# A change to a kernel

A Trainium2 kernel in raw Bass. Each change is traced through the code before it is run; then its result is given, and at the end why.

## The inputs

From the reference program:

~~~python
D_MODEL = 1024
BATCH = 1
SEQ = 256
DEPTH = 2
CHUNK = 64
N_MIXERS = 2
POOL_WINDOWS = (2, 4, 8, 16)
POOL_GROUPS = len(POOL_WINDOWS)
POOL_GW = D_MODEL // POOL_GROUPS
N_HEADS = 16
HEAD_DIM = D_MODEL // N_HEADS
LEFT_CHUNKS = 8
BAND_CHUNKS = LEFT_CHUNKS + 1
BAND = BAND_CHUNKS * CHUNK
REL_CLIP = 256
D_FF = 2816
CONV_W = 3
N_A = (DEPTH + 1) // 2
N_B = DEPTH // 2
EPS = 1e-6
DEPTH_2 = 1
RET_HEADS = 8
RET_DK = 64
RET_DV = 128
RET_CHUNK = 128
ROPE_BASE = 10000.0
SB_HEADS = 8
SB_DH = 64
SB_BLOCK = 128
PEER_HEADS = 8
N_KEYS = 128
N_EXPERTS = N_KEYS * N_KEYS
PEER_TOPK = 16
PEER_DKEY = 256
PEER_CHUNK = 128
RET_QK = RET_HEADS * RET_DK
RET_V = RET_HEADS * RET_DV
SB_W = SB_HEADS * SB_DH
IN_SIZES = (RET_QK, RET_QK, RET_V, RET_V, SB_W, SB_W, SB_W, D_MODEL, D_MODEL)
IN_WIDTH = sum(IN_SIZES)
_drawn_inputs = setup_inputs
def setup_inputs(seed=0):
    out = dict(first_inputs(seed))
    for name, value in second_inputs(seed + 1).items():
        if name != "x":
            out[name + "_2"] = value
    return out
def setup_inputs(seed=0):
    import zlib
    import numpy as np
    out = dict(_drawn_inputs(seed))
    spreads = {}
    factors = {'attn_q_norm': 8.0,
     'attn_k_norm': 8.0,
     'attn_rel_bias': 3.495,
     'ffn_conv_b': 3.16,
     'norm_attn_2': 3.824,
     'ret_q_norm_2': 7.126,
     'ret_k_norm_2': 7.228,
     'ret_group_norm_2': 20.917,
     'sb_q_norm_2': 32.76,
     'sb_k_norm_2': 30.467,
     'norm_ffn_2': 28.128}
    for name, (base, spread) in spreads.items():
        noise = np.random.default_rng([zlib.crc32(name.encode()), seed]).standard_normal(out[name].shape)
        drawn = base * np.exp(spread * noise) if base else spread * noise
        out[name] = __import__('jax').numpy.asarray(drawn.astype(out[name].dtype))
    for name, factor in factors.items():
        out[name] = (out[name] * factor).astype(out[name].dtype)
    return out
~~~

## The kernel

This version passes the check below. Parts that the changes do not touch are left out, as marked.

~~~python
import math
from contextlib import ExitStack
import numpy as np
import concourse.bass as bass
from concourse import mybir
F = mybir.dt.float32
R = mybir.dt.float32r
U32 = mybir.dt.uint32
B16 = mybir.dt.bfloat16
ALU = mybir.AluOpType
ACT = mybir.ActivationFunctionType
AX = mybir.AxisListType.X
T = 256
D = 1024
KD = D // 128
FF = 2816
JF = FF // 128
EPS = 1e-6
NRAW = 4
# ... lines 20 to 69 left out
    return names
ORDER = _order()
N_BLOCKS = len(ORDER)
AT = {name: b for b, name in enumerate(ORDER)}
# ... lines 74 to 87 stand in the diff
    _made[low_on_pool(_b)] += 1
    LOW.append((low_on_pool(_b), _made[low_on_pool(_b)]))
ATT_BANK = [4 + n % 3 for n in range(16)]
SQK_BANK = [4, 5, 6, 4, 5, 6, 4, 5]
RQK_BANK = [5, 6, 4, 5, 6, 4, 5, 6]
SCO_BANK = [(2, 3), (0, 1)] * 4
PTR_BANK = [(2, 3), (0, 1)] * 3 + [(2, 3), (5, 6)]
PV_BANK = [0, 1, 0, 1, 4, 7, 5, 6]
Z_BANK = [(2, 3), (0, 1)] * 2
ZV_BANK = [0, 1, 2, 3]
# ... lines 98 to 115 stand in the diff
    return 2 * h + i + 1 if h < 8 else 16 + (h - 8) + 1
def c128(i):
    return slice(128 * i, 128 * i + 128)
# ... lines 119 to 125 stand in the diff
        def sb(name, shape, dt=F, where=None):
            return (where or ctx).enter_context(nc.sbuf_tensor(name, shape, dt))
        def sem(name):
            return ctx.enter_context(nc.semaphore(name))
        XT = sb("XT", [128, KD, T])
        HH, HL = sb("HH", [128, KD, T], R), sb("HL", [128, KD, T], R)
        GH, GL = sb("GH", [128, 2, T], R), sb("GL", [128, 2, T], R)
        RAW = sb("RAW", [128, NRAW, BLK])
        WH, WL = sb("WH", [128, NSPLIT, BLK], R), sb("WL", [128, NSPLIT, BLK], R)
        PAR, COM = sb("PAR", [128, NPAR]), sb("COM", [128, NCOMMON])
        NHALF, ONEC = sb("NHALF", [128, 2, 8]), sb("ONEC", [128, 1])
        RN = sb("RN", [128, T])
        SM = [sb(f"SM{i}", [128, 2]) for i in range(3)]
        bank = [ctx.enter_context(nc.psum_tensor(f"ps{i}", [128, 512], F)) for i in range(8)]
        IDENT, ONE = COM[:, 0:128], COM[:, 128:129]
# ... lines 141 to 149 left out
        SQN = sb("SQN", [128, KD, T], F, early)
        PAD = T + 16
        with ExitStack() as ph:
            INV = sb("INV", [128, 64], F, ph)
            H0 = sb("H0", [128, KD, PAD], F, ph)
            PA, PB = sb("PA", [128, KD, PAD], F, ph), sb("PB", [128, KD, PAD], F, ph)
            Y = sb("Y", [128, KD, T], F, ph)
# ... lines 157 to 159 left out
        with ExitStack() as ph:
            B = sb("B", [128, 16, 384], F, ph)
            BLK2, SEL2 = sb("BLK2", [128, 2], F, ph), sb("SEL2", [8, 512], F, ph)
            Q, K = sb("Q", [128, KD, T], F, ph), sb("K", [128, KD, T], F, ph)
            VN = sb("VN", [128, 2, D], F, ph)
            SS, PT = sb("SS", [128, 16, 384], F, ph), sb("PT", [128, 16, 384], F, ph)
            SQG = sb("SQG", [128, 4, T], F, ph)
            AH, AL = sb("AH", [128, KD, T], R, ph), sb("AL", [128, KD, T], R, ph)
# ... lines 168 to 170 left out
        with ExitStack() as ph:
# ... lines 172 to 178 left out
            RV, SV = sb("RV", [128, 2, D], F, ph), sb("SV", [128, 2, 512], F, ph)
            RG, GA, GB = (sb(n, [128, KD, T], F, ph) for n in ("RG", "GA", "GB"))
            SBH, SBL = sb("SBH", [128, 4, T], R, ph), sb("SBL", [128, 4, T], R, ph)
            RTH, RTL = sb("RTH", [128, KD, T], R, ph), sb("RTL", [128, KD, T], R, ph)
            ZS, LS, NS = (sb(n, [128, 2, 768], F, ph) for n in ("ZS", "LS", "NS"))
            SQM = sb("SQM", [128, 4, T], F, ph)
            RP = sb("RP", [128, 2, T], F, ph)
            MS = [[sb(f"MS{k}{i}", [128, 2, 8], F, ph) for i in range(3)] for k in range(2)]
            MT = [sb(f"MT{k}", [8, T], F, ph) for k in range(2)]
        early.close()
# ... lines 189 to 202 stand in the diff
            top -= m * n
            return BIG[:, top:top + m * n].rearrange("p (m n) -> p m n", n=n)
        KEY, QT = scratch(2, 128), scratch(16, T)
        SC = [scratch(16, 128), scratch(16, 128)]
# ... lines 207 to 210 left out
        CV = scratch(8, 16)
        CI, AB = scratch(8, 16).bitcast(U32), scratch(8, 16).bitcast(U32)
        AF, IF = scratch(8, 16), scratch(16, 16)
        CAND, OH = scratch(1, 2048)[:, 0, :], scratch(1, 2048)[:, 0, :]
# ... lines 215 to 221 stand in the diff
        d_dec = [sem(f"d_dec{i}") for i in range(4)]
        d_par, d_con, d_inv, d_sel, d_mid, d_iota, d_key, d_out = (sem(n) for n in (
            "d_par", "d_con", "d_inv", "d_sel", "d_mid", "d_iota", "d_key", "d_out"))
        s_blk, s_hi, s_lo, s_lop = (sem(n) for n in ("s_blk", "s_hi", "s_lo", "s_lop"))
        s_x, s_hh, s_hl, s_sq, s_sum, s_n1, s_ms, s_pw, s_iv, s_bc, s_rn, s_acc = (sem(n) for n in (
            "s_x", "s_hh", "s_hl", "s_sq", "s_sum", "s_n1", "s_ms", "s_pw", "s_iv", "s_bc", "s_rn", "s_acc"))
        s_const, s_zero, s_h0, s_wp, s_wv, s_yt, s_ph, s_pl, s_bs, s_pm, s_py = (sem(n) for n in (
            "s_const", "s_zero", "s_h0", "s_wp", "s_wv", "s_yt", "s_ph", "s_pl", "s_bs", "s_pm", "s_py"))
        s_v0, s_a1, s_v1, s_cv, s_silu, s_srn, s_v3, s_gh, s_gl = (sem(n) for n in (
            "s_v0", "s_a1", "s_v1", "s_cv", "s_silu", "s_srn", "s_v3", "s_gh", "s_gl"))
        s_ev, s_evn, s_evsq, s_hsum, s_hms, s_hpow, s_hinv, s_htr, s_hrt, s_hsel, s_hfin = (sem(n) for n in (
            "s_ev", "s_evn", "s_evsq", "s_hsum", "s_hms", "s_hpow", "s_hinv", "s_htr", "s_hrt", "s_hsel", "s_hfin"))
        s_mb, s_sco, s_bia, s_max, s_neg, s_exp, s_rec, s_prob, s_ptr, s_pt, s_pv, s_ah, s_al = (sem(n) for n in (
            "s_mb", "s_sco", "s_bia", "s_max", "s_neg", "s_exp", "s_rec", "s_prob", "s_ptr", "s_pt", "s_pv", "s_ah", "s_al"))
        s_z, s_zc, s_zl, s_zn, s_zm, s_zs, s_zt, s_za, s_ze, s_zw, s_zv, s_sbh, s_sbl = (sem(n) for n in (
            "s_z", "s_zc", "s_zl", "s_zn", "s_zm", "s_zs", "s_zt", "s_za", "s_ze", "s_zw", "s_zv", "s_sbh", "s_sbl"))
# ... lines 238 to 247 stand in the diff
        def low(eng, b):
            eng.wait_ge(s_hi, b + 1)
            wh, wl = WH[:, b % NSPLIT, :], WL[:, b % NSPLIT, :]
            ins = eng.tensor_tensor(wl, RAW[:, b % NRAW, :], wh.bitcast(F), ALU.subtract)
            ins.then_inc(s_lop if LOW[b][0] else s_lo, 1)
        def sync_program(sp):
            for k in range(4):
                two = slice(2 * k, 2 * k + 2)
# ... lines 256 to 259 left out
            for b in range(N_BLOCKS):
# ... lines 261 to 282 left out
                if b == PQ + 6:
                    sp.wait_ge(s_n1, 6)
                    sp.dma_start(IOTA, con_at("iota")).then_inc(d_iota, 16)
# ... lines 286 to 288 left out
            for k in range(4):
                sp.wait_ge(s_xo, 2 * k + 2)
                sp.dma_start(out[:, 2 * k:2 * k + 2, :], XT[:, 2 * k:2 * k + 2, :]).then_inc(d_out, 16)
            sp.wait_ge(d_out, 64)
        def pool_program(pool):
# ... lines 294 to 302 left out
            def low_if_mine(b):
                if low_on_pool(b):
                    low(pool, b)
# ... lines 306 to 316 left out
            for step in range(4):
                sh, at = 1 << step, (2 << step) - 1
                dst = (PA, PB)[step % 2][:, 6:8, :]
                if step:
                    pool.wait_ge(s_wp, step)
                pool.tensor_tensor(dst[:, :, at:PAD], src[:, :, at:PAD], src[:, :, at - sh:PAD - sh], ALU.add).then_inc(s_wp, 1)
                src = dst
            power(1)
            def ffn(l):
                for j in range(JF):
                    q = JF * l + j
                    pool.wait_ge(s_silu, q + 1)
                    pool.tensor_tensor(FS[:, j % 2, :], FS[:, j % 2, :], RN[:, :], ALU.mult).then_inc(s_srn, 1)
            ffn(0)
            power(2)
            for n in range(3, 32):
# ... lines 333 to 337 left out
                low_if_mine(ATT + n + 2)
# ... lines 339 to 348 left out
            for n in range(3, 50):
                for c in (0, 1, 2) if n == 3 else (n - 1,):
# ... lines 351 to 354 left out
                    elif 12 <= c < 20:
# ... lines 356 to 360 left out
                if n >= 30 and (n - 30) % 5 == 0 and n <= 45:
                    retention_square((n - 30) // 5)
                if n >= 32 and (n - 32) % 5 == 0 and n <= 47:
# ... lines 364 to 380 stand in the diff
                if b >= NSPLIT:
                    act.wait_ge(s_blk, b - NSPLIT + 1)
                act.activation(WH[:, b % NSPLIT, :], RAW[:, b % NRAW, :], ACT.Copy).then_inc(s_hi, 1)
            def enter(r):
                b0 = ENTRY[r]
                for m in range(KD):
                    act.wait_ge(s_x, 8 * r - 8 + m + 1)
                    if r == 1 and m == 0:
                        act.wait_ge(s_blk, 2)
                    act.activation(HH[:, m, :], XT[:, m, :], ACT.Identity, scale=par_col(GAIN[r], m)).then_inc(s_hh, 1)
                act.wait_ge(s_n1, r)
                for m in range(KD):
# ... lines 393 to 396 left out
            for m in range(KD):
# ... lines 398 to 400 left out
            for g in range(4):
                act.wait_ge(s_yt, g + 1)
                act.activation(HH[:, 2 * g:2 * g + 2, :], Y[:, 2 * g:2 * g + 2, :], ACT.Copy).then_inc(s_ph, 1)
# ... lines 404 to 408 left out
            for m in range(KD):
                if m == 3 or m == 7:
                    act.wait_ge(s_blk, m // 4 + 1)
# ... lines 412 to 419 left out
            def ffn(l):
# ... lines 421 to 427 left out
                def product_high(j):
                    if j >= 2:
                        act.wait_ge(s_blk, AT[f"out{l}", j - 2] + 1)
# ... lines 431 to 450 left out
            def natural(dst, c, two, b):
                act.wait_ge(s_blk, b + 1)
# ... lines 453 to 522 left out
            for n in range(3, 72):
# ... lines 524 to 556 left out
                if n in RBR_SLOT:
                    m = RBR_SLOT[n]
                    if m >= 2:
                        act.wait_ge(s_blk, AT["wout", m - 2] + 1)
# ... lines 561 to 563 left out
            def scores_copied(q4):
                for t_ in range(2):
                    act.wait_ge(s_scm, 2 * q4 + t_ + 1)
                    act.activation(SC[t_][:, 4 * q4:4 * q4 + 4, :],
                                   bank[7 - t_][:, :].rearrange("p (a b) -> p a b", b=128), ACT.Copy).then_inc(s_sc, 1)
            def gates_exp(t_):
                act.wait_ge(s_gt, 3 * t_ + 1)
                act.activation(GT, GT, ACT.Exp).then_inc(s_gt, 1)
            def gelu(c):
                n = tokens_before(c)
                act.wait_ge(s_blk, UP + c + 1)
                src = bank[4 + (c + 1) % 2]
                if n == 0:
                    act.activation(BIG3[:, c, :], src[:, 0:T], ACT.Gelu_apprx_tanh).then_inc(s_gel, 1)
# ... lines 578 to 580 left out
                if tmg_of(c) >= 2:
                    act.wait_ge(s_tmg, tmg_of(c) - 1)
                act.activation(GT_[:, c % 2, 0:n], src[:, 0:n], ACT.Gelu_apprx_tanh).then_inc(s_gel, 1)
            def met(i, n):
                act.wait_ge(s_mm, i + 1)
                src = bank[7 - i % 2][:, :].rearrange("p (t c) -> p c t", t=4)
                act.activation(BIG3[:, n:128, 4 * i:4 * i + 4], src[:, n:128, :], ACT.Copy).then_inc(s_mc, 1)
            for l in range(3, 16):
# ... lines 589 to 596 stand in the diff
            scores_copied(3)
            for c in range(128):
                if c:
                    gelu(c - 1)
                    for i in range(meets_before(c - 1), meets_before(c)):
                        met(i, c)
                    high(UP + c + 2)
                if c in EXP_SLOT:
                    gates_exp(EXP_SLOT[c])
            gelu(127)
            for c in range(128):
                if c == 0:
                    act.wait_ge(s_tmg, tmg_of(127) + 1)
                if c >= 2:
                    act.wait_ge(s_blk, WP + c - 1)
                act.activation(GH[:, c % 2, :], BIG3[:, c, :], ACT.Copy).then_inc(s_gh, 1)
                if WP + c + 2 < N_BLOCKS:
                    high(WP + c + 2)
        def tensor_program(pe):
            def mm(o, l, r, start, stop):
                return pe.matmul(o, l, r, start=start, stop=stop, skip_group_check=True)
            def mm3(o, lh, ll, rh, rl, start, stop):
# ... lines 619 to 625 stand in the diff
                        pe.wait_ge(s_hl, per_k + k + 1)
                    c = slice(base + 128 * k, base + 128 * k + 128)
# ... lines 628 to 637 stand in the diff
                for m in range(KD):
                    if free is not None and m % 2 == 0:
                        free(m // 2)
                    ins = mm3(acc(m), wh[:, c128(m)], wl[:, c128(m)], hi, lo, first and m % 2 == 0, last)
                    if last and m in (1, 3, 5):
                        ins.then_inc(s_acc, 1)
                ins.then_inc(s_blk, 1)
            def natural(b, kb, two):
                wait_low(pe, b)
                wh, wl = WH[:, b % NSPLIT, :], WL[:, b % NSPLIT, :]
                for t_ in range(2):
                    for k2 in range(2):
                        k, c = 2 * kb + k2, slice(512 * k2, 512 * k2 + 512)
                        ins = mm3(bank[two[t_]][:, :], HH[:, k, c128(t_)], HL[:, k, c128(t_)], wh[:, c], wl[:, c],
                                  k == 0, k == KD - 1)
                ins.then_inc(s_blk, 1)
            def norm_sum(r, o):
                pe.wait_ge(s_sum, 7 * r + 7)
                mm(o[:, 0:1], SQN[:, 0, c128(0)], ONE, True, True)
                mm(o[:, 1:2], SQN[:, 0, c128(1)], ONE, True, True).then_inc(s_n1, 1)
            def norm_spread(r, o):
                pe.wait_ge(s_iv, 4 * r + 4)
                mm(o[:, c128(0)], SM[0][:, 0:1].to_broadcast([128, 128]), IDENT, True, True)
                mm(o[:, c128(1)], SM[0][:, 1:2].to_broadcast([128, 128]), IDENT, True, True).then_inc(s_bc, 1)
            def enter(r):
                b0 = ENTRY[r]
                b1, b2 = (bank[7], bank[7]) if r == 5 else (bank[0], bank[1])
                block(b0, bank[4][:, 0:T], per_k=8 * r - 8)
                block(b0 + 1, bank[5][:, 0:T])
                norm_sum(r, b1)
                block(b0 + 2, bank[6][:, 0:T])
# ... lines 669 to 672 left out
            for half in range(2):
                wait_low(pe, half)
                for g2 in range(2):
                    g = 2 * half + g2
                    pe.wait_ge(s_pl, g + 1)
                    for mo in range(2):
# ... lines 679 to 681 left out
                        for k in range(2):
                            c = slice(512 * g2 + 128 * mo + 256 * k, 512 * g2 + 128 * mo + 256 * k + 128)
                            ins = mm3(bank[4 + m % 4][:, 0:T], WH[:, half, c], WL[:, half, c], HH[:, 2 * g + k, :],
                                      HL[:, 2 * g + k, :], k == 0, k == 1)
                        ins.then_inc(s_blk if m in (3, 7) else s_pm, 1)
            enter(1)
            def ffn(l):
                base = JF * l
                def out_block(j):
                    pe.wait_ge(s_gl, base + j + 1)
                    accumulate(AT[f"out{l}", j], GH[:, j % 2, :], GL[:, j % 2, :], j == 0, j == JF - 1)
                for j in range(1, JF):
                    if j >= 2:
                        pe.wait_ge(s_v3, base + j - 1)
                    block(AT[f"val{l}", j], bank[5 + 2 * (j % 2)][:, 0:T])
                    if j < JF - 1:
                        pe.wait_ge(s_v0, base + j)
# ... lines 699 to 703 left out
            def head_sums(h, sqs, blk, taken):
# ... lines 705 to 708 left out
                for i, sq in enumerate(sqs):
                    for k in range(2):
                        o = 8 * k + cpc * i
                        ins = mm(bank[7][:, o:o + cpc], sq[:, c128(k)], blk, True, True)
                ins.then_inc(s_hsum, 1)
            def head_turn(h, small, w):
                pe.wait_ge(s_hinv, 4 * h + 4)
                for k in range(2):
                    ins = pe.transpose(bank[7][0:w, T + 128 * k:T + 128 * k + 128], small[0][:, k, 0:w], IDENT)
                ins.then_inc(s_htr, 1)
            def head_spread(h, rt, sel, w, two):
                pe.wait_ge(s_hrt, h + 1)
                for i in range(2 * len(two)):
                    ins = mm(bank[two[i // 2]][:, T * (i % 2):T * (i % 2) + T], sel[0:w, c128(i)], rt[0:w, :], True, True)
                    if i % 2:
                        ins.then_inc(s_hsel, 1)
# ... lines 725 to 734 left out
            def scores(m):
# ... lines 736 to 741 left out
                for a in range(2):
                    o, r = bank[SCO_BANK[m][a]], head_rows(a)
                    mm(o[:, 0:128], Q[r, m, 0:128], K[r, m, 0:128], True, True)
                    mm(o[:, 128:384], Q[r, m, 128:256], K[r, m, :], True, True).then_inc(s_sco, 1)
            def turn(m):
# ... lines 747 to 751 left out
                for a in range(2):
                    for i in range(3):
                        ins = pe.transpose(bank[PTR_BANK[m][a]][:, c128(i)], SS[:, 2 * m + a, c128(i)], IDENT)
                    ins.then_inc(s_ptr, 1)
            def values(m):
# ... lines 757 to 765 left out
                for a in range(2):
                    h, r = 2 * m + a, head_rows(a)
                    mm(o[r, 0:T], VN[:, 0, 64 * h:64 * h + 64], PT[:, h, 0:T], True, False)
                    ins = mm(o[r, 128:T], VN[:, 1, 64 * h:64 * h + 64], PT[:, h, T:384], False, True)
# ... lines 770 to 775 left out
            for n in range(3, 32):
                def half():
                    if 4 <= n <= 16 and n % 4 == 0:
                        attention_group(n // 4 - 1, 0)
                    if 6 <= n <= 18 and n % 4 == 2:
                        attention_group((n - 6) // 4, 2)
# ... lines 782 to 840 left out
            def stick_values(m):
# ... lines 842 to 845 left out
                for a in range(2):
                    h, r, l2 = 2 * m + a, head_rows(a), LS[:, m % 2, 384 * a:384 * a + 384]
                    mm(o[r, 0:T], SV[:, 0, 64 * h:64 * h + 64], l2[:, 0:T], True, False)
                    ins = mm(o[r, 128:T], SV[:, 1, 64 * h:64 * h + 64], l2[:, T:384], False, True)
# ... lines 850 to 863 left out
            def retention_values(m):
# ... lines 865 to 869 left out
                for a in range(2):
                    h, o, st = 2 * m + a, T * a, ZS[:, m % 2, 384 * a:384 * a + 384]
                    mm(bank[2][:, o:o + T], RV[:, 0, c128(h)], st[:, 0:T], True, False)
                    ins = mm(bank[2][:, o + 128:o + T], RV[:, 1, c128(h)], st[:, T:384], False, True)
                ins.then_inc(s_u2, 1)
            def retention_centre(m):
# ... lines 876 to 878 left out
                mm(bank[3][:, :], CEN[:, :], LS[:, m % 2, 0:512], True, True).then_inc(s_u3, 1)
# ... lines 880 to 888 left out
            for n in range(3, 72):
                def half():
                    if n in (4, 8, 16, 20):
                        mixer_group({4: 4, 8: 5, 16: 6, 20: 7}[n], 0)
                    if n in (6, 10, 18, 22):
                        mixer_group({6: 4, 10: 5, 18: 6, 22: 7}[n], 2)
# ... lines 895 to 924 left out
                elif n < 56:
# ... lines 926 to 928 left out
                    for g in range(2):
                        i = 24 + 2 * (n - 52) + g
                        pe.wait_ge(s_ev, 32 + i - 2)
                        project(b, bank[4 + i % 3][:, 0:T], SBH, SBL, 4, 512 * g).then_inc(s_blk if g else s_sbm, 1)
# ... lines 933 to 953 left out
                for m in range(4):
# ... lines 955 to 957 left out
                    elif u == 1:
                        retention_values(m)
                    elif u == 2:
                        retention_centre(m)
                    elif 4 <= u <= 6:
                        retention_group(m, u - 4)
            enter(5)
            for m in range(KD):
                ins = mm(acc(m), IDENT, XT[:, m, :], m % 2 == 0, False)
            ins.then_inc(s_xin, 1)
            def key_scores(q4):
                pe.wait_ge(d_key, 16)
                pe.wait_ge(s_qt, 4 * q4 + 4)
                for t_ in range(2):
                    if q4:
                        pe.wait_ge(s_sc, 2 * q4 - 1 + t_)
                    elif t_ == 0:
                        pe.wait_ge(s_rn, 5)
                    for l in range(4 * q4, 4 * q4 + 4):
                        ins = mm(bank[7 - t_][:, c128(l % 4)], QT[:, l, c128(t_)], KEY[:, l % 2, :], True, True)
                    ins.then_inc(s_scm, 1)
            def route_turn(t_):
                pe.wait_ge(s_gt, 3 * t_ + 3)
                pe.wait_ge(s_sc, 8)
# ... lines 982 to 1004 stand in the diff
                    pe.wait_ge(s_qt, 15 + c)
                else:
                    pe.wait_ge(s_gel, c - 1)
# ... lines 1008 to 1017 stand in the diff
        def vector_program(dve):
            def tt(o, a, b, op):
                return dve.tensor_tensor(o, a, b, op)
            def stt(o, a, s, b, op0, op1):
                return dve.scalar_tensor_tensor(out=o, in0=a, scalar=s, in1=b, op0=op0, op1=op1)
            def low_if_mine(b):
                if not low_on_pool(b):
                    low(dve, b)
            def squares_added(r):
                for m in range(1, KD):
# ... lines 1028 to 1044 left out
            def enter(r):
                b0 = ENTRY[r]
                def x_low(m):
                    dve.wait_ge(s_hh, 8 * r - 8 + m + 1)
                    stt(HL[:, m, :], XT[:, m, :], par_col(GAIN[r], m), HH[:, m, :].bitcast(F), ALU.mult,
                        ALU.subtract).then_inc(s_hl, 1)
                for m in range(KD):
                    if r >= 2:
                        if m == 6:
                            dve.wait_ge(s_blk, b0)
# ... lines 1055 to 1067 left out
                dve.tensor_copy(RN[:, :], (bank[7] if r == 5 else bank[1])[:, 0:T]).then_inc(s_rn, 1)
# ... lines 1069 to 1080 left out
            for g in range(3):
                two = slice(2 * g, 2 * g + 2)
                src = H0[:, two, :]
                for step in range(g + 1):
                    sh, at = 1 << step, (2 << step) - 1
# ... lines 1086 to 1090 left out
                    tt(dst[:, :, at:PAD], src[:, :, at:PAD], src[:, :, at - sh:PAD - sh], ALU.add).then_inc(s_wv, 1)
# ... lines 1092 to 1094 left out
            def pooled_low(g):
                two = slice(2 * g, 2 * g + 2)
                dve.wait_ge(s_ph, g + 1)
                tt(HL[:, two, :], Y[:, two, :], HH[:, two, :].bitcast(F), ALU.subtract).then_inc(s_pl, 1)
            dve.wait_ge(d_inv, 16)
            for g in range(4):
# ... lines 1101 to 1106 left out
                stt(Y[:, two, :], src[:, :, 16:PAD], 1.0 / w, H0[:, two, 16:PAD], ALU.mult, ALU.subtract).then_inc(s_wv, 1)
# ... lines 1108 to 1112 left out
                tt(Y[:, two, 0:w - 1], Y[:, two, 0:w - 1], H0[:, two, 16:15 + w], ALU.subtract).then_inc(s_yt, 1)
# ... lines 1114 to 1124 left out
            def ffn(l):
                base = JF * l
# ... lines 1127 to 1298 left out
            for n in range(3, 72):
# ... lines 1300 to 1304 left out
                for c in (0, 1, 2) if n == 3 else (n - 1,):
# ... lines 1306 to 1322 left out
                    elif n in RBR_SLOT:
                        m = RBR_SLOT[n]
                        r = RP[:, m % 2, :]
                        dve.wait_ge(s_blk, b + 1)
# ... lines 1327 to 1330 left out
                if n in RBR_SLOT:
                    m = RBR_SLOT[n]
                    dve.wait_ge(s_gh, 2 * JF + m + 1)
                    tt(GL[:, m % 2, :], RP[:, m % 2, :], GH[:, m % 2, :].bitcast(F), ALU.subtract).then_inc(s_gl, 1)
# ... lines 1335 to 1374 left out
            nr = 0
            def done(ins):
                nonlocal nr
                nr += 1
                ins.then_inc(s_route, 1)
            def top16(src, work, vals, idx):
                dve.wait_ge(s_route, nr)
                done(dve.max(vals[:, 0:8], src))
                dve.wait_ge(s_route, nr)
                done(dve.max_index(idx[:, 0:8], vals[:, 0:8], src))
                done(dve.match_replace(work, vals[:, 0:8], src, NEG))
                dve.wait_ge(s_route, nr)
                done(dve.max(vals[:, 8:16], work))
                dve.wait_ge(s_route, nr)
# ... lines 1389 to 1391 left out
            def keys_top(u):
                q4, t_, l = u // 8, u // 4 % 2, 4 * (u // 8) + u % 4
                dve.wait_ge(s_sc, 2 * q4 + t_ + 1)
                top16(SC[t_][:, l, :], S2[:, 0:128], TV[t_][:, l, :], TI[t_][:, l, :])
            def pairs_top(t_):
                tv = TV[t_].rearrange("p (h s) k -> p h s k", s=2)
                dve.wait_ge(s_route, nr)
                done(tt(SC4, bc(tv[:, :, 0, :], 3), bc(tv[:, :, 1, :], 2), ALU.add))
                for h in range(8):
                    top16(CAND[:, 256 * h:256 * h + 256], S2, CV[:, h, :], CI[:, h, :])
            def soft_start(t_):
                dve.wait_ge(s_route, nr)
                tt(GT, CV, CV[:, :, 0:1].to_broadcast([128, 8, 16]), ALU.subtract).then_inc(s_gt, 1)
            def choice(t_):
                done(dve.tensor_copy(IF, TI[t_]))
                ifh = IF.rearrange("p (h s) k -> p h s k", s=2)
                i16 = IOTA[:, 0:16].unsqueeze(1).unsqueeze(1).to_broadcast([128, 8, 16, 16])
                for side, dst in ((0, I1F), (1, I2F)):
                    dve.wait_ge(s_route, nr)
                    if side == 0:
                        done(dve.tensor_scalar(AB, CI, 4, None, ALU.logical_shift_right))
                    else:
                        done(dve.tensor_scalar(AB, CI, 15, None, ALU.bitwise_and))
                    dve.wait_ge(s_route, nr)
                    done(dve.tensor_copy(AF, AB))
                    dve.wait_ge(s_route, nr)
                    done(tt(OH4, bc(AF, 3), i16, ALU.is_equal))
                    dve.wait_ge(s_route, nr)
                    done(tt(OH4, OH4, bc(ifh[:, :, side, :], 2), ALU.mult))
                    dve.wait_ge(s_route, nr)
                    done(dve.tensor_reduce(dst, OH4, AX, ALU.add))
            def soft_end(t_):
                dve.wait_ge(s_gt, 3 * t_ + 2)
                done(dve.tensor_reduce(SMX, GT, AX, ALU.add))
                dve.wait_ge(s_route, nr)
                done(dve.reciprocal(SMX, SMX))
                dve.wait_ge(s_route, nr)
                tt(GT, GT, SMX.unsqueeze(2).to_broadcast([128, 8, 16]), ALU.mult).then_inc(s_gt, 1)
            def rows(t_):
                cols = c128(t_)
# ... lines 1432 to 1461 stand in the diff
                dve.wait_ge(s_bt, i + 1)
                dve.wait_ge(s_gel, n)
                tt(dst, dst, src[:, 0:n, :], ALU.mult).then_inc(s_mm, 1)
            def gated(c):
                n, g = tokens_before(c), tmg_of(c)
                if n:
                    dve.wait_ge(s_gel, c + 1)
                    dve.wait_ge(s_mc, meets_before(c))
                    dve.wait_ge(s_mm, meets_before(c))
                    tt(BIG3[:, c, 0:n], BIG3[:, c, 0:n], GT_[:, c % 2, 0:n], ALU.mult).then_inc(s_tmg, 1)
            dve.wait_ge(s_xin, 1)
# ... lines 1473 to 1479 stand in the diff
                    tt(QT[:, k, :], bank[6 if k == 2 else 4 if k == 0 else 5 if k == 1 else 4 + (k + 1) % 2][:, 0:T],
                       RN[:, :], ALU.mult).then_inc(s_qt, 1)
                low_if_mine(PQ + l + 2)
                if 5 <= l < 16:
                    keys_top(2 * (l - 5))
                    keys_top(2 * (l - 5) + 1)
            for m in range(KD):
                dve.wait_ge(s_hh, 40 + m + 1)
                tt(HL[:, m, :], XT[:, m, :], HH[:, m, :].bitcast(F), ALU.subtract).then_inc(s_hl, 1)
            for u in range(22, 32):
                keys_top(u)
            pairs_top(0)
            soft_start(0)
            choice(0)
            soft_end(0)
            pairs_top(1)
            rows(0)
            soft_start(1)
# ... lines 1498 to 1511 stand in the diff
                tt(GL[:, c % 2, :], BIG3[:, c, :], GH[:, c % 2, :].bitcast(F), ALU.subtract).then_inc(s_gl, 1)
                if WP + c + 2 < N_BLOCKS:
                    low_if_mine(WP + c + 2)
            for m in range(KD):
                if m == 6:
                    dve.wait_ge(s_blk, N_BLOCKS)
                elif m % 2 == 0:
                    dve.wait_ge(s_acc, 12 + m // 2 + 1)
                dve.tensor_copy(XT[:, m, :], acc(m)).then_inc(s_xo, 1)
        block = ctx.enter_context(nc.Block())
        block.sync(sync_program)
        block.gpsimd(pool_program)
        block.scalar(scalar_program)
        block.tensor(tensor_program)
        block.vector(vector_program)
# ... lines 1527 to 1560 left out
    for at, (name, idx) in enumerate(ORDER):
        w[at] = parts[name][idx]
    return w
def _params(i):
    def two(v):
        return np.concatenate([v, v]).reshape(128, 1)
    cols = [_vec(i["mix_norm"][0]), _vec(i["mix_norm"][1]), _vec(i["ffn_norm"][0]), _vec(i["ffn_norm"][1]),
# ... lines 1568 to 1573 left out
    return np.ascontiguousarray(np.concatenate(cols, axis=1))
def _relative(table):
    q = np.arange(128)[:, None]
    at = np.concatenate([256 + q - np.arange(128)[None, :], 384 + q - np.arange(T)[None, :]], axis=1)
# ... lines 1578 to 1633 left out
~~~

## The check

Each version is built for the chip and then run in the instruction-level simulator with its race detector on. The run must end, and the outputs must be finite and agree with the reference within bounds. A version can fail by a data race, a semaphore race, a deadlock, NaN or inf, wrong values, a read of memory that it has not written, or a refusal by the build. The simulator fills memory that was never written with NaN and refuses most reads of bytes that still belong to an earlier tile.

## Change 1, to the kernel above

~~~diff
--- before.py
+++ after.py
@@ -74,14 +74,14 @@
 ENTRY = [0, AT["gate0", 0], AT["qk", 0], AT["gate1", 0], AT["sqk", 0], AT["pq", 0]]
 GAIN = ["mix_norm0", "ffn_norm0", "mix_norm1", "ffn_norm1", "norm_attn_2", "norm_ffn_2"]
 ATT, MIX, PQ, UP, WP = AT["qk", 0], AT["sqk", 0], AT["pq", 0], AT["u", 0], AT["w", 0]
-FIRST_BATCH = 31
-NBATCH = T // 8
+NQUAD = T // 4
+ROUTED = 42
+QUAD = [ROUTED + 13 * i // 10 for i in range(NQUAD)]
+QUAD_AT = {c: i for i, c in enumerate(QUAD)}
 def low_on_pool(b):
     if ATT + 5 <= b < ENTRY[3]:
         return b % 3 == 0
-    if PQ + 5 <= b < UP + FIRST_BATCH + 2:
-        return True
-    return UP + FIRST_BATCH + 2 <= b < WP and b % 2 == 0
+    return PQ + 5 <= b < UP + ROUTED + 2
 LOW = []
 _made = [0, 0]
 for _b in range(N_BLOCKS):
@@ -98,18 +98,13 @@
 PV_SLOT = {22: 0, 23: 2, 25: 4, 26: 6}
 GATED_SLOT = {38: 0, 39: 1, 44: 2, 49: 3}
 RBR_SLOT = {57: 0, 58: 1, 60: 2, 62: 3, 64: 4, 66: 5, 68: 6, 70: 7}
-EXP_SLOT = {15: 0, 28: 1}
+EXP_SLOT = {21: 0, 38: 1}
 def tokens_before(c):
-    n = 0
-    for q in range(NBATCH):
-        for k in range(2):
-            if FIRST_BATCH + 3 * q + 2 + k <= c:
-                n = 8 * q + 4 * k + 4
-    return n
+    return 4 * meets_before(c)
 def tmg_of(c):
     return sum(tokens_before(k) > 0 for k in range(c))
 def meets_before(c):
-    return tokens_before(c) // 4
+    return sum(at + 2 <= c for at in QUAD)
 def head_fin(h, i):
     return 4 * h + i + 1 if h < 8 else 32 + 2 * (h - 8) + i + 1
 def head_sel(h, i):
@@ -119,7 +114,8 @@
 def head_rows(a):
     return slice(64 * a, 64 * a + 64)
 SPANS = ((0, 128), (128, 384))
-TURN_SLOT = {18: 0, 31: 1}
+TURN_SLOT = {27: 0, 42: 1}
+ROUTE_STEPS = 1 + 5 * 48 + 2 * (1 + 11 + 2 + 10)
 def build(nc, wall, par, con, xt, rel, keys, out):
     ctx = ExitStack()
     with ctx:
@@ -189,14 +185,13 @@
         with ExitStack() as ph:
             IOTA = sb("IOTA", [128, 128], F, ph)[:, :]
             BIG = sb("BIG", [128, 128 * T], F, ph)
-            RB = sb("RB", [128, 5, T], B16, ph)
-            IREP = sb("IREP", [128, 128, 8], B16, ph)
+            RB = sb("RB", [128, 5, T], F, ph)
+            IOTB = sb("IOTB", [128, 128], B16, ph)[:, :]
             GT_ = sb("GT_", [128, 2, T], F, ph)
-            OX = sb("OX", [128, 1024], B16, ph)
+            GB16 = sb("GB16", [128, 128], B16, ph)[:, :]
         BIG3 = BIG[:, :].rearrange("p (c t) -> p c t", t=T)
         XB = XT[:, :, :].rearrange("p k t -> p (k t)").bitcast(B16)
-        O1, O2, P1, P2 = (XB[:, 1024 * k:1024 * k + 1024].rearrange("p (i t) -> p i t", t=8) for k in range(4))
-        P3 = OX[:, :].rearrange("p (i t) -> p i t", t=8)
+        ONEH = XB.rearrange("p (s a t i) -> p s a t i", s=2, a=4, t=4)
         top = 128 * T
         def scratch(m, n):
             nonlocal top
@@ -215,7 +210,7 @@
         SMX = scratch(1, 8)[:, 0, :]
         SC4 = CAND.rearrange("p (h a b) -> p h a b", h=8, a=16)
         OH4 = OH.rearrange("p (h a b) -> p h a b", h=8, a=16)
-        assert top // T > FIRST_BATCH
+        assert top // T > ROUTED
         d_x = [sem(f"d_x{i}") for i in range(4)]
         d_raw = [sem(f"d_raw{i}") for i in range(NRAW)]
         d_rel = [sem(f"d_rel{i}") for i in range(4)]
@@ -238,10 +233,10 @@
         s_rot, s_rs, s_rc, s_rr, s_u1, s_ud, s_u2, s_uy, s_u3, s_uc, s_uq, s_ug, s_rth, s_rtl = (sem(n) for n in (
             "s_rot", "s_rs", "s_rc", "s_rr", "s_u1", "s_ud", "s_u2", "s_uy", "s_u3", "s_uc", "s_uq", "s_ug", "s_rth", "s_rtl"))
         s_rgs, s_gas, s_gbs, s_sbm, s_rp = (sem(n) for n in ("s_rgs", "s_gas", "s_gbs", "s_sbm", "s_rp"))
-        s_xin, s_xn, s_qt, s_scm, s_sc, s_route, s_gt, s_rtr = (sem(n) for n in (
-            "s_xin", "s_xn", "s_qt", "s_scm", "s_sc", "s_route", "s_gt", "s_rtr"))
-        s_oh, s_pd, s_pp, s_bt, s_mm, s_mc, s_gel, s_tmg, s_xo = (sem(n) for n in (
-            "s_oh", "s_pd", "s_pp", "s_bt", "s_mm", "s_mc", "s_gel", "s_tmg", "s_xo"))
+        s_xin, s_xn, s_qt, s_pqk, s_scm, s_sc, s_route, s_gt, s_rtr = (sem(n) for n in (
+            "s_xin", "s_xn", "s_qt", "s_pqk", "s_scm", "s_sc", "s_route", "s_gt", "s_rtr"))
+        s_pd, s_pp, s_bt, s_mm, s_mc, s_gel, s_tmg, s_xo = (sem(n) for n in (
+            "s_pd", "s_pp", "s_bt", "s_mm", "s_mc", "s_gel", "s_tmg", "s_xo"))
         def wait_low(eng, b):
             pool_made, n = LOW[b]
             eng.wait_ge(s_lop if pool_made else s_lo, n)
@@ -364,17 +359,20 @@
                     m = (n - 32) // 5
                     head_power(8 + m, MS[m % 2], 2)
             power(5)
-            def weighted(q):
-                pool.wait_ge(s_oh, 2 * q + 2)
-                if q:
-                    pool.wait_ge(s_bt, 2 * q)
-                pool.tensor_tensor(P3, O2, RB[:, 4, 8 * q:8 * q + 8].unsqueeze(1).to_broadcast([128, 128, 8]),
-                                   ALU.mult).then_inc(s_pp, 1)
+            def weighted(i):
+                if i >= 2:
+                    pool.wait_ge(s_bt, i - 1)
+                for t in range(4):
+                    j = 4 * i + t
+                    ins = pool.tensor_scalar(ONEH[:, i % 2, 3, t, :], IOTB, RB[:, 1, j:j + 1], RB[:, 4, j:j + 1],
+                                             ALU.is_equal, ALU.mult)
+                ins.then_inc(s_pp, 1)
             for b in range(PQ + 3, WP):
                 low_if_mine(b + 2)
-                c = b - UP
-                if c >= FIRST_BATCH and (c - FIRST_BATCH) % 3 == 0 and (c - FIRST_BATCH) // 3 < NBATCH:
-                    weighted((c - FIRST_BATCH) // 3)
+                if b == UP + ROUTED:
+                    pool.wait_ge(s_route, ROUTE_STEPS)
+                if b - UP in QUAD_AT:
+                    weighted(QUAD_AT[b - UP])
         def scalar_program(act):
             def high(b):
                 act.wait_ge(d_raw[b % NRAW], 16 * (b // NRAW + 1))
@@ -589,8 +587,8 @@
                 high(PQ + l + 2)
                 if l in (4, 8, 12):
                     scores_copied(l // 4 - 1)
-            act.wait_ge(s_blk, PQ + 16)
             for m in range(KD):
+                act.wait_ge(s_pqk, m + 1)
                 act.wait_ge(s_xn, m + 1)
                 act.activation(HH[:, m, :], XT[:, m, :], ACT.Copy).then_inc(s_hh, 1)
             high(UP + 2)
@@ -619,7 +617,7 @@
                 mm(o, lh, rh, start, False)
                 mm(o, lh, rl, False, False)
                 return mm(o, ll, rh, False, stop)
-            def project(b, o, hi, lo, nk=KD, base=0, per_k=None, half=None):
+            def project(b, o, hi, lo, nk=KD, base=0, per_k=None, half=None, done_k=None):
                 wh, wl = WH[:, b % NSPLIT, :], WL[:, b % NSPLIT, :]
                 for k in range(nk):
                     if per_k is not None:
@@ -628,10 +626,12 @@
                     ins = mm3(o, wh[:, c], wl[:, c], hi[:, k, :], lo[:, k, :], k == 0, k == nk - 1)
                     if k == 3 and half is not None:
                         half()
+                    if done_k is not None and k < nk - 1:
+                        ins.then_inc(done_k, 1)
                 return ins
-            def block(b, o, hi=HH, lo=HL, per_k=None, half=None):
+            def block(b, o, hi=HH, lo=HL, per_k=None, half=None, done_k=None):
                 wait_low(pe, b)
-                project(b, o, hi, lo, KD, 0, per_k, half).then_inc(s_blk, 1)
+                project(b, o, hi, lo, KD, 0, per_k, half, done_k).then_inc(s_blk, 1)
             def accumulate(b, hi, lo, first=False, last=False, free=None):
                 wait_low(pe, b)
                 wh, wl = WH[:, b % NSPLIT, :], WL[:, b % NSPLIT, :]
@@ -982,23 +982,23 @@
                 for i, src in enumerate((I1F, I2F, GT)):
                     ins = pe.transpose(bank[7][:, c128(i)], src.rearrange("p a b -> p (a b)"), IDENT)
                 ins.then_inc(s_rtr, 1)
-            def gate_matmuls(q, k):
-                i = 2 * q + k
-                o = bank[7 - k]
-                pe.wait_ge(s_pd, 2 * q + 2)
-                pe.wait_ge(s_pp, q + 1)
-                if q:
+            def gate_matmuls(i):
+                o = bank[7 - i % 2]
+                pe.wait_ge(s_pd, i + 1)
+                pe.wait_ge(s_pp, i + 1)
+                if i >= 2:
                     pe.wait_ge(s_mc, i - 1)
-                for t in range(4 * k, 4 * k + 4):
-                    for p, P in enumerate((P1, P2, P3)):
-                        ins = mm(o[:, c128(t % 4)], O1[:, :, t], P[:, :, t], p == 0 and t % 4 == 0, p == 2)
+                for t in range(4):
+                    for p in range(3):
+                        ins = mm(o[:, c128(t)], ONEH[:, i % 2, 0, t, :], ONEH[:, i % 2, p + 1, t, :], p == 0 and t == 0,
+                                 p == 2)
                 ins.then_inc(s_bt, 1)
             for l in range(3, 16):
                 def half():
                     if l in (4, 8, 12):
                         key_scores(l // 4 - 1)
                 pe.wait_ge(s_qt, l - 2 if l == 3 else 2 if l == 4 else l - 1)
-                block(PQ + l, bank[4 + (l + 1) % 2][:, 0:T], half=half)
+                block(PQ + l, bank[4 + (l + 1) % 2][:, 0:T], half=half, done_k=s_pqk if l == 15 else None)
             key_scores(3)
             for c in range(128):
                 if c < 2:
@@ -1008,10 +1008,8 @@
                 block(UP + c, bank[4 + (c + 1) % 2][:, 0:T], per_k=40 if c == 0 else None)
                 if c in TURN_SLOT:
                     route_turn(TURN_SLOT[c])
-                if c >= FIRST_BATCH + 1 and c - FIRST_BATCH - 1 < 3 * NBATCH:
-                    q, step = divmod(c - FIRST_BATCH - 1, 3)
-                    if step < 2:
-                        gate_matmuls(q, step)
+                if c - 1 in QUAD_AT:
+                    gate_matmuls(QUAD_AT[c - 1])
             for c in range(128):
                 pe.wait_ge(s_gl, 2 * JF + 8 + c + 1)
                 accumulate(WP + c, GH[:, c % 2, :], GL[:, c % 2, :], False, c == 127)
@@ -1432,30 +1430,29 @@
                 dve.wait_ge(s_rtr, t_ + 1)
                 done(dve.tensor_copy(RB[:, 0:2, cols], bank[7][:, 0:T].rearrange("p (a b) -> p a b", b=128)))
                 done(dve.tensor_copy(GT_[:, 0, cols], bank[7][:, T:384]))
+                for k in range(2):
+                    dve.wait_ge(s_route, nr)
+                    done(dve.tensor_copy(GB16, GT_[:, 0, cols]))
+                    dve.wait_ge(s_route, nr)
+                    done(dve.tensor_copy(RB[:, 2 + k, cols], GB16))
+                    dve.wait_ge(s_route, nr)
+                    done(tt(GT_[:, 0, cols], GT_[:, 0, cols], RB[:, 2 + k, cols], ALU.subtract))
                 dve.wait_ge(s_route, nr)
-                done(dve.tensor_copy(RB[:, 2, cols], GT_[:, 0, cols]))
+                done(dve.tensor_copy(GB16, GT_[:, 0, cols]))
                 dve.wait_ge(s_route, nr)
-                done(tt(GT_[:, 1, cols], GT_[:, 0, cols], RB[:, 2, cols], ALU.subtract))
-                dve.wait_ge(s_route, nr)
-                done(dve.tensor_copy(RB[:, 3, cols], GT_[:, 1, cols]))
-                dve.wait_ge(s_route, nr)
-                done(tt(GT_[:, 1, cols], GT_[:, 1, cols], RB[:, 3, cols], ALU.subtract))
-                dve.wait_ge(s_route, nr)
-                done(dve.tensor_copy(RB[:, 4, cols], GT_[:, 1, cols]))
-            def one_hots(q):
-                sl = slice(8 * q, 8 * q + 8)
-                def row(i):
-                    return RB[:, i, sl].unsqueeze(1).to_broadcast([128, 128, 8])
-                if q == 0:
+                done(dve.tensor_copy(RB[:, 4, cols], GB16))
+            def one_hots(i):
+                if i == 0:
                     dve.wait_ge(s_route, nr)
-                else:
-                    dve.wait_ge(s_bt, 2 * q)
-                    dve.wait_ge(s_pp, q)
-                tt(O2, row(1), IREP[:, :, :], ALU.is_equal).then_inc(s_oh, 1)
-                tt(O1, row(0), IREP[:, :, :], ALU.is_equal).then_inc(s_oh, 1)
-                dve.wait_ge(s_oh, 2 * q + 1)
-                tt(P1, O2, row(2), ALU.mult).then_inc(s_pd, 1)
-                tt(P2, O2, row(3), ALU.mult).then_inc(s_pd, 1)
+                elif i >= 2:
+                    dve.wait_ge(s_bt, i - 1)
+                for t in range(4):
+                    j, o = 4 * i + t, ONEH[:, i % 2, :, t, :]
+                    dve.tensor_scalar(o[:, 0, :], IOTB, RB[:, 0, j:j + 1], None, ALU.is_equal)
+                    dve.tensor_scalar(o[:, 1, :], IOTB, RB[:, 1, j:j + 1], RB[:, 2, j:j + 1], ALU.is_equal, ALU.mult)
+                    ins = dve.tensor_scalar(o[:, 2, :], IOTB, RB[:, 1, j:j + 1], RB[:, 3, j:j + 1], ALU.is_equal,
+                                            ALU.mult)
+                ins.then_inc(s_pd, 1)
             def meet(i, n):
                 src = bank[7 - i % 2][:, :].rearrange("p (t c) -> p c t", t=4)
                 dst = BIG3[:, 0:n, 4 * i:4 * i + 4]
@@ -1473,7 +1470,7 @@
             for m in range(KD):
                 stt(XT[:, m, :], XT[:, m, :], par_col("norm_ffn_2", m), RN[:, :], ALU.mult, ALU.mult).then_inc(s_xn, 1)
             dve.wait_ge(d_iota, 16)
-            dve.tensor_copy(IREP[:, :, :], IOTA.unsqueeze(2).to_broadcast([128, 128, 8]))
+            done(dve.tensor_copy(IOTB, IOTA))
             for l in range(3, 17):
                 for k in (0, 1, 2) if l == 3 else (l - 1,):
                     dve.wait_ge(s_blk, PQ + k + 1)
@@ -1498,14 +1495,14 @@
             choice(1)
             soft_end(1)
             rows(1)
-            for c in range(FIRST_BATCH, 128):
+            assert nr == ROUTE_STEPS
+            for c in range(ROUTED, 128):
                 for i in range(meets_before(c - 1), meets_before(c)):
                     meet(i, c)
                 gated(c - 1)
                 low_if_mine(UP + c + 2)
-                q, step = divmod(c - FIRST_BATCH, 3)
-                if step == 0 and q < NBATCH:
-                    one_hots(q)
+                if c in QUAD_AT:
+                    one_hots(QUAD_AT[c])
             gated(127)
             for c in range(128):
                 dve.wait_ge(s_gh, 2 * JF + 8 + c + 1)
~~~

### Trace

1. Hunks, in the diff's order.
- Constants: `FIRST_BATCH`/`NBATCH` go; `NQUAD` = 64, `ROUTED` = 42, `QUAD`, `QUAD_AT` come. `low_on_pool` is now true only for PQ+5 <= b < UP+44 in this part.
- `EXP_SLOT` becomes 21, 38; `TURN_SLOT` 27, 42; `tokens_before` and `meets_before` are rebuilt on `QUAD`; `ROUTE_STEPS` is new.
- Buffers: `RB` to fp32, `IREP`/`OX` out, `IOTB`/`GB16` in, `ONEH` over the bytes of `XT`.
- Semaphores: `s_pqk` added, `s_oh` removed.
- Pool: `weighted(i)` per quad, and a wait on `s_route`.
- ACT: `act.wait_ge(s_blk, PQ + 16)` becomes a per-m wait on `s_pqk`.
- PE: `project`/`block` gain `done_k`; `gate_matmuls(i)` per quad; block PQ+15 passes `done_k=s_pqk`.
- DVE: `rows` split through `GB16`, `one_hots(i)`, `IOTB` copy with `done`, an assert on `nr`, the loop from 42.

2. Shapes and space. `XT` has 8*256 fp32 = 4096 bf16 per partition; `ONEH` is 2*4*4*128 = 4096. It fits. The last phase was 512+131072+2560+2048+2048+2048 = 140288 B and becomes 512+131072+5120+256+2048+256 = 139264 B, so it shrinks.

3. `ROUTE_STEPS` = 1 + 240 + 2*24 = 289. By the code: the `IOTB` copy gives 1. `keys_top` runs 22 times in the loop and 10 after it, `pairs_top` makes 8 calls twice, so `top16` runs 48 times. Four `done` calls of `top16` are printed and a fifth (the index of the second eight) lies in left-out lines 1389-1391. Per half: `pairs_top` 1, `choice` 1+2*5 = 11, `soft_end` 2, `rows` 2+6+2 = 10. The constant agrees if the unseen fifth is there.

4. Quads. `QUAD` starts 42, 43, 44, 45, 47, 48, 49, 51; i=31 gives 82; i=63 gives 42+81 = 123. The entries are distinct, and 123+2 = 125 <= 127, so all 64 quads meet. At c=44 `meet(0, 44)` waits `s_bt` 1, from PE at c=43. `gate_matmuls(2)` at c=45 waits `s_mc` 1, from `met(0, 44)` on ACT, which waits `s_mm` 1, from DVE at c=44. DVE at c=44 needs `s_gel` 44, fed by block UP+43, already issued. No cycle here. i=63 at PE c=124 waits `s_mc` 62 from `met(61)`, QUAD[61] = 121, ACT trip 123, which precedes it.

5. Do the low halves still have makers? Pool makes up to UP+43, the last at b=UP+41, before its wait on `s_route` at b=UP+42. DVE's first trip c=42 makes UP+44, and c=126, 127 make WP and WP+1. Every block has one.

6. `ONEH` over `XT`: can Pool write while `XT` is still read? PE's identity products are covered by `dve.wait_ge(s_xin, 1)`, and ACT's copies by DVE's wait `s_hh` 40+m+1. DVE's `HL` reads feed `s_hl`, which PE's block UP waits on before `s_rtr`, and `rows` waits on that. Pool's `pool.wait_ge(s_route, ROUTE_STEPS)` stands behind all of it. Slot reuse is held by `s_bt` i-1 on both writers.

7. `rows`: `GB16` receives bf16 of the gate, `RB[:, 2]` its fp32 image, and `GT_[:, 0]` the remainder; each step waits `s_route, nr`. `GB16` is rewritten only after the copy that read it has counted. `IOTB` holds 0..127, exact in bf16. Pointer scalars in one instruction must share a dtype; both are fp32 columns of `RB`.

8. Now `s_pqk`. ACT's lines:
`for m in range(KD):`
`act.wait_ge(s_pqk, m + 1)`
KD = 8, so the values waited for are 1, 2, ..., 8. The increments in `project`:
`if done_k is not None and k < nk - 1:`
`ins.then_inc(done_k, 1)`
`block` calls it with nk = KD = 8, so k = 0..6 increment and k = 7 does not. That makes 7.

9. Does something else supply the eighth? The returned `ins` of k=7 gets `.then_inc(s_blk, 1)` in `block`, a different semaphore. The only call with `done_k` is `block(PQ + l, ..., done_k=s_pqk if l == 15 else None)`, and l == 15 occurs once in `range(3, 16)`. The semaphore is created by this change, so left-out untouched lines cannot increment it. The calls in `enter` and `ffn` leave `done_k` at None. The final value of `s_pqk` is 7.

10. Trips on ACT: m=0 waits 1, met once k=0's products end. m=3 waits 4, met by k=3. m=6 waits 7, met by k=6. m=7 waits 8 and is never met. The removed wait `s_blk, PQ + 16` covered k=7, and no such wait replaces it.

11. Consequences. ACT stops before writing `HH[:, 7, :]`, so `s_hh` stays at 47. DVE's loop stops at m=7 on `dve.wait_ge(s_hh, 40 + m + 1)` = 48, so `s_hl` lacks its last step. ACT never reaches `high(UP + 2)` or `scores_copied(3)`. PE's block UP with `per_k=40` waits `s_hl` 48 at k=7 and stops. Pool waits for `s_hi` of UP+2. The sync engine waits on `s_xo`. Nothing can release any of them.

12. Could an earlier fault come first? For m=0..6 ACT overwrites `HH[:, m]` after the products of k=m have finished, by increments attached to the matmul itself. The Trainium skill's PSUM page says an engine-attached update fires on completion, so those overwrites are ordered. At c=27, bank 7 for `route_turn` would be guarded by `s_sc` 8, and bank 7 reuse at quad 0 by `s_pd` 1 after `rows(1)`, but neither is reached.

13. Weighing. The only fault found is the count of 7 increments against a wait for 8. It is met on every schedule, right after the PQ blocks and before the new routing code runs. The build's assert on `nr` matches as far as it is printed. The forecast is that the run stops with ACT waiting on `s_pqk` for ever.

Verdict before the run: it deadlocks (chance of passing: 2 in 100).

### Result

The version deadlocked.

~~~text
DeadlockException: Deadlock detected!
simulate(): machine quiescent with 24 timeline(s) still parked — deadlock:
  core 0 I-11932: parked on SemWait { wait: SyncWait { sync_type: semaphore, id: 130, ant_name: Some("s_hl"), wait_mode: sem_ge_imm, wait_value: Some(48), wait_reg: None }, receive_overhead_ns: 29 }
  core 0 I-1395: parked on SemWait { wait: SyncWait { sync_type: semaphore, id: 125, ant_name: Some("s_hi"), wait_mode: sem_ge_imm, wait_value: Some(257), wait_reg: None }, receive_overhead_ns: 35 }
[cut]
~~~

## Trying a fix

Steps 8 to 11 found it: seven `s_pqk` increments against a wait for 8. The message's `s_hl` 48 is PE's k=7 wait; `s_hi` 257 is likely Pool's for UP+2. ACT needs k=7's completion, which `s_blk` PQ+16 already signals, without a second increment on one matmul.

~~~diff
--- before.py
+++ after.py
@@ -589,5 +589,8 @@
                     scores_copied(l // 4 - 1)
             for m in range(KD):
-                act.wait_ge(s_pqk, m + 1)
+                if m < KD - 1:
+                    act.wait_ge(s_pqk, m + 1)
+                else:
+                    act.wait_ge(s_blk, PQ + 16)
                 act.wait_ge(s_xn, m + 1)
                 act.activation(HH[:, m, :], XT[:, m, :], ACT.Copy).then_inc(s_hh, 1)
~~~

The seven early overwrites keep their per-k waits, and m=7 waits for the block's own completion count, which PE reaches without needing anything later from ACT. No buffer, count or semaphore is added. The remaining risk is a fault in the quad routing that the deadlock hid: the fifth `done` of `top16` agrees with the assert at build, and the bank, `ONEH` and `GT_` orders hold in the printed lines, so a pass is the likelier outcome. Chance of passing: 86 in 100.

The patched version passed the check.

The run confirms that the missing count was what stopped the kernel, and that the quad routing behind it passes in the simulator; the patched version was not run on a chip. The patch cures the fault. It gives up no overlap: the first seven copies keep their per-k waits, and the eighth has to follow k = 7 in any case. As for a second increment on the k = 7 matmul, the printed code shows no instruction with two.

## Why change 1 failed

A wait for at least n is met only if the increments that can arrive add up to at least n. The rule is counting, from the code. Before the change `act.wait_ge(s_blk, PQ + 16)` protected all eight copies into `HH`, since the last matmul of the block carries that increment. A chip would hang too: the Trainium skill's page on debugging hangs lists unsatisfiable semaphore waits as a cause.

The trace in hindsight. The forecast was right; steps 8 to 10 decided it. Step 11 foresaw PE's wait and likely Pool's. Its line "The sync engine waits on `s_xo`" was a guess: that wait follows the loop over all `N_BLOCKS`, whose slot waits are left out, so sync likely stops inside the loop. Step 3 rested on left-out lines for the fifth `done` of `top16`; the build passes the assert on `nr`, which bears out 289. The quad schedule and the `ONEH` reuse lie after the stop, so the first result settled neither; the patched version's pass supports them in the simulator only.

To carry over. When one completion wait is split into per-step waits, count the increments against the highest value waited for. Look above all at the last step, whose instruction may carry a different semaphore.
